# A change to a kernel

A Trainium2 kernel in raw Bass. Each change is traced through the code before it is run; then its result is given, and at the end why.

## The inputs

From the reference program:

~~~python
D_MODEL = 1024
BATCH = 1
SEQ = 512
DEPTH = 2
GRID_W = 64
CTX_LEN = 256
N_MIXERS = 2
N_A_LAYERS = (DEPTH + 1) // 2
N_B_LAYERS = DEPTH // 2
CHUNK = 64
EPS = 1e-6
N_MOD = 6
A_HEADS = 8
A_DK = D_MODEL // 16
A_DV = D_MODEL // 8
A_PROJ = 2 * A_HEADS * A_DK + 2 * A_HEADS * A_DV + 4 * A_HEADS
CONV_W = 5
B_HEADS = 8
B_DK = D_MODEL // B_HEADS
B_DV = D_MODEL // B_HEADS
B_PROJ = 2 * B_HEADS * B_DK + 2 * B_HEADS * B_DV
ROPE_BASE = 10000.0
N_EXPERTS = 16
EXPERT_FF = D_MODEL
CAPACITY_FACTOR = 2
DEPTH_2 = 1
MIX_WIDTH = D_MODEL
DA_HEADS = 4
DA_QK_DIM = 64
DA_V_DIM = 2 * DA_QK_DIM
DA_WIDTH = DA_HEADS * DA_V_DIM
GLA_HEADS = 4
GLA_V_DIM = 64
GLA_K_DIM = GLA_V_DIM // 2
GLA_WIDTH = GLA_HEADS * GLA_V_DIM
GLA_GATE_RANK = 16
GLA_GATE_NORM = 16.0
GLA_CHUNK = 64
POOL_WINDOWS = (2, 4, 8, 16)
POOL_GROUPS = 4
POOL_WIDTH = MIX_WIDTH - DA_WIDTH - GLA_WIDTH
POOL_GROUP_DIM = POOL_WIDTH // POOL_GROUPS
DA_Q_COLS = DA_HEADS * 2 * DA_QK_DIM
DA_V_COLS = DA_WIDTH
def setup_inputs(seed=0):
    out = dict(first_inputs(seed))
    for name, value in second_inputs(seed + 1).items():
        if name != "x":
            out[name + "_2"] = value
    return out
def setup_inputs(seed=0):
    import zlib
    import numpy as np
    out = dict(_drawn_inputs(seed))
    spreads = {}
    factors = {'norm_mix_g': 4.553,
     'norm_ffn_g': 4.888,
     'mlstm_conv_b': 8.0,
     'mlstm_igate_b': 8.0,
     'mlstm_head_norm_g': 5.833,
     'ret_group_norm_g': 8.0,
     'lambda_vecs_2': 5.166,
     'gla_gate_b_2': 5.596}
    for name, (base, spread) in spreads.items():
        noise = np.random.default_rng([zlib.crc32(name.encode()), seed]).standard_normal(out[name].shape)
        drawn = base * np.exp(spread * noise) if base else spread * noise
        out[name] = jnp.asarray(drawn.astype(out[name].dtype))
    for name, factor in factors.items():
        out[name] = (out[name] * factor).astype(out[name].dtype)
    return out
~~~

## The kernel

This version passes the check below. Parts that the changes do not touch are left out, as marked.

~~~python
from contextlib import ExitStack
import numpy as np
import concourse.bass as bass
from concourse import mybir
F32 = mybir.dt.float32
U32 = mybir.dt.uint32
ACT = mybir.ActivationFunctionType
ALU = mybir.AluOpType
AX_X = mybir.AxisListType.X
P = 128
D = 1024
KT = D // P
LAT, CTX = 512, 256
TOK = LAT + CTX
LT, CT = LAT // P, CTX // P
TT = LT + CT
# ... lines 17 to 19 left out
HEADS = 8
# ... lines 21 to 71 left out
class Kept:
    def __init__(self, nc, ctx):
        sb = lambda n, s: ctx.enter_context(nc.sbuf_tensor(n, s, F32))
# ... lines 75 to 86 left out
    def cols(self, name, n):
        at = VEC_AT[name]
        return self.vec[:, at:at + n, 0]
def square_sums(ctx, nc, K, name, parts, ready, sq=None, pairs=False):
    if sq is None:
        sq = ctx.enter_context(nc.sbuf_tensor(f"{name}_sq", [P, 2, TOK], F32))
    def squares(act, sig, c=None):
# ... lines 94 to 104 left out
        step = Steps(pool, sig["sq_summed"])
# ... lines 106 to 112 left out
class Feed:
# ... lines 114 to 116 left out
        self.first = [0]
# ... lines 118 to 123 left out
        self.sig = Signals(nc, name)
# ... lines 125 to 132 left out
    def slot(self, c):
        _, kt, cols = self.layers[self.at]
        return self.slots[:, (self.first[self.at] + c) % self.SLOTS, 0:kt * cols].rearrange("p (k n) -> p k n", k=kt)
    def fill(self, sp, free, limit=None):
        end = min(self.first[-1], self.first[self.at] + free + self.SLOTS, limit or self.first[-1])
        while self.asked < end:
            layer, c = self.place(self.asked)
            w, kt, cols = self.layers[layer]
# ... lines 141 to 150 left out
class Modulations:
    def __init__(self, nc, ctx, K, dram, sig, name, parts):
        sb = lambda n, s: ctx.enter_context(nc.sbuf_tensor(f"{name}_{n}", s, F32))
        pb = lambda n, s: ctx.enter_context(nc.psum_tensor(f"{name}_{n}", s, F32))
        self.K, self.dram, self.sig, self.parts = K, dram, sig, parts
# ... lines 156 to 159 left out
        sig = self.sig
# ... lines 161 to 174 left out
    def finish(self, dve, n):
        sig, K = self.sig, self.K
        layer, part = self.parts[n]
        dve.wait_ge(sig["ada_turned"], n + 1)
        turned = self.ps_t[:, 0:2 * P].rearrange("p (b c r) -> p c b r", b=2, c=4)
        at = VEC_AT["ada_b"] + layer * 48 + part * KT
        bias = K.vec[:, at:at + KT, 0].rearrange("p (c b) -> p c b", b=2)
        for r in range(2):
            out = K.mod[:, layer, r, part * KT:(part + 1) * KT, 0].rearrange("p (c b) -> p c b", b=2)
            ins = dve.tensor_tensor(out, turned[:, :, :, r], bias, ALU.add)
        if part in (1, 4):
            ins.then_inc(sig["ada_scale"], 1)
            dve.wait_ge(sig["ada_scale"], sum(p in (1, 4) for _, p in self.parts[:n + 1]))
            g = VEC_AT["norm_mix_g" if part == 1 else "norm_ffn_g"] + layer * KT
            for r in range(2):
                ins = dve.scalar_tensor_tensor(K.gain[:, layer, part // 3, r, :, 0],
                                               K.mod[:, layer, r, part * KT:(part + 1) * KT, 0], 1.0,
                                               K.vec[:, g:g + KT, 0], ALU.add, ALU.mult)
        ins.then_inc(sig["ada_mod"], 1)
class SideModulations(Modulations):
    PIECES = 4
    def __init__(self, nc, ctx, K, dram, sig, name, parts, room=None, blocks=None):
        sb = lambda n, s: ctx.enter_context(nc.sbuf_tensor(f"{name}_{n}", s, F32))
        self.K, self.dram, self.sig, self.parts = K, dram, sig, parts
# ... lines 199 to 209 left out
    def piece(self, pe, m):
        sig = self.sig
        n, p = m // self.PIECES, m % self.PIECES
        pe.wait_ge(sig["ada_landed"], 16 * (m + 1))
        if n >= 1 and p == 0:
            pe.wait_ge(sig["ada_mod"], n)
        for q in range(2):
            k = 2 * p + q
            for c in range(4):
                mm = pe.matmul(self.ps[32 * c:32 * c + 32, :], self.K.cond[:, k], self.w[:, q, c],
                               start=(k == 0), stop=(k == KT - 1), skip_group_check=True)
        mm.then_inc(sig["ada_piece"], 1)
# ... lines 222 to 226 left out
    def keep_row(self, dve, n):
        dve.wait_ge(self.sig["ada_piece"], self.PIECES * (n + 1))
        dve.tensor_copy(self.row[:], self.ps).then_inc(self.sig["ada_row"], 1)
class LateShift:
    CUTS = ((0, 4), (4, 6), (6, 8))
    def __init__(self, nc, K, dram, sixth, last):
        self.K, self.dram, self.sig, self.rooms = K, dram, Signals(nc, "late"), (sixth, last)
# ... lines 234 to 242 left out
        sig = self.sig
# ... lines 244 to 254 left out
    def keep_row(self, dve):
        dve.wait_ge(self.sig["product"], 1)
        dve.tensor_copy(self.row[:], self.ps).then_inc(self.sig["row"], 1)
    def finish(self, dve):
        K = self.K
        dve.wait_ge(self.sig["turned"], 1)
        turned = self.ps_t.rearrange("p (b c r) -> p c b r", b=2, c=4)
        bias = K.cols("ada_b", KT).rearrange("p (c b) -> p c b", b=2)
        for r in range(2):
            ins = dve.tensor_tensor(K.mod[:, 0, r, 0:KT, 0].rearrange("p (c b) -> p c b", b=2), turned[:, :, :, r], bias, ALU.add)
        ins.then_inc(self.sig["made"], 1)
def first_stage(nc, K, dram, prefetch):
    sig = Signals(nc, "first")
# ... lines 268 to 326 left out
def seven(nc, K, dram, name, feed, rhs, sums, evacuate, make=True, by_token=False, mods=(), room=None, on_scalar=None,
          after=None, beside=None, limit=None, norm=None):
    _, kt, cols = feed.layers[feed.at]
# ... lines 330 to 335 left out
    N = width if by_token else half
    sig = Signals(nc, name)
    beside = beside or {}
# ... lines 339 to 353 left out
    with ExitStack() as ctx:
        S = ctx.enter_context(nc.sbuf_tensor(f"{name}_s", [P, 2, 3, hk, width], F32))
        keep = ctx.enter_context(nc.sbuf_tensor(f"{name}_keep", [P, 4, N], F32))
        first, fifth, U, V = (keep[:, n] for n in range(4))
        ps = ctx.enter_context(nc.psum_tensor(f"{name}_ps", [P, 7, 512], F32))
        side = SideModulations(nc, ctx, K, dram, sig, name, mods, room) if mods else None
# ... lines 360 to 364 left out
        with nc.Block() as block:
            @block.sync
            def _(sp):
# ... lines 368 to 372 left out
                for c, (g, t) in enumerate(items):
                    if "sync_with" in beside:
                        beside["sync_with"](sp, c, lambda: sp.wait_ge(sig["product"], 7 * c))
# ... lines 376 to 442 left out
            def _(act):
                if norm:
                    norm.scalar(act)
                for c, (g, t) in enumerate(items):
# ... lines 447 to 449 left out
                    act.activation(first, bank(c, 0), ACT.Copy).then_inc(sig["kept"], 1)
# ... lines 451 to 454 left out
                    if on_scalar:
                        act.wait_ge(sig["product"], made(c, 2))
                        on_scalar(act, 2 * c, 0, half, bank(c, 0)).then_inc(sig["c11"], 1)
# ... lines 458 to 460 left out
            def _(dve):
                step = Steps(dve, sig["dve"])
                def weight_sums(g):
# ... lines 464 to 468 left out
                    dve.tensor_tensor(A(g, 1, 0), A(g, 0, 0), A(g, 1, 0), ALU.subtract).then_inc(sig["s"], 1)
                    dve.wait_ge(sig["s"], 4 * g + 1)
                    dve.tensor_tensor(s2, s1, A(g, 0, 0), ALU.subtract).then_inc(sig["s"], 1)
                    dve.wait_ge(sig["s"], 4 * g + 3)
                    dve.tensor_tensor(s4, A(g, 0, 1), s2, ALU.subtract).then_inc(sig["s"], 1)
# ... lines 474 to 477 left out
                if make:
                    dve.tensor_tensor(T1, B(0, 1), B(0, 0), ALU.subtract).then_inc(sig["t"], 1)
                if not norm:
                    weight_sums(0)
                if make:
                    dve.wait_ge(sig["t"], 1)
                    dve.tensor_tensor(T2, B(1, 1), T1, ALU.subtract).then_inc(sig["t"], 1)
                    dve.tensor_tensor(T3, B(1, 1), B(0, 1), ALU.subtract).then_inc(sig["t"], 1)
                    dve.wait_ge(sig["t"], 2)
                    dve.tensor_tensor(T4, B(1, 0), T2, ALU.subtract).then_inc(sig["t"], 1)
                if "vector" in beside:
                    beside["vector"](dve, sig)
                for c, (g, t) in enumerate(items):
# ... lines 491 to 500 left out
                    dve.tensor_tensor(U, bank(c, 3), first, ALU.add).then_inc(sig["u"], 1)
# ... lines 502 to 532 left out
def tails(K):
    return [t[:, k:k + 4, LAT:TOK] for t in (K.x, K.h) for k in (0, 4)]
def silu_behind(out, width):
    def first(act, n, a, b, psum):
        return act.activation(out[:, n, a:b], psum, ACT.Silu)
    def others(act, sig, c):
        act.wait_ge(sig["c12"], c + 1)
        act.activation(out[:, 2 * c, width // 2:width], out[:, 2 * c, width // 2:width], ACT.Silu)
        act.wait_ge(sig["c21"], c + 1)
        act.activation(out[:, 2 * c + 1, 0:width], out[:, 2 * c + 1, 0:width], ACT.Silu)
    return first, others
def add_into(out):
    return lambda dve, step, n, a, b, psum, extra: plus(dve, out[:, n, a:b], psum, extra)
# ... lines 546 to 550 left out
    def __init__(self, K, segments, gain, shift, given=False, late=None):
        self.K, self.segments, self.gain, self.shift, self.given, self.late = K, segments, gain, shift, given, late
        self.tiles = segments[-1][1] // P
    def begin(self, nc, ctx, sig, name, ps, columns):
        self.sig, self.ps, self.columns = sig, ps, columns
        sb = lambda n, s: ctx.enter_context(nc.sbuf_tensor(f"{name}_{n}", s, F32))
# ... lines 557 to 561 left out
        K, sig = self.K, self.sig
# ... lines 563 to 573 left out
        K, sig = self.K, self.sig
# ... lines 575 to 589 left out
        K, sig, n = self.K, self.sig, self.tiles
# ... lines 591 to 610 left out
        self.K, self.once = K, once
    def begin(self, nc, ctx, sig, name, ps, columns):
        self.sig, self.ps = sig, ps
        sb = lambda n, s: ctx.enter_context(nc.sbuf_tensor(f"{name}_{n}", s, F32))
# ... lines 615 to 624 left out
        K, sig = self.K, self.sig
# ... lines 626 to 630 left out
        K, sig = self.K, self.sig
        step = Steps(dve, sig["norm_dve"])
# ... lines 633 to 647 left out
def modulated_norm(K, layer, part, segments, given=False, late=None):
# ... lines 649 to 665 left out
def log_sigmoid_on_vector(dve, steps, sig, key, z, y, s, out):
    steps(dve.scalar_tensor_tensor(y, z, -1.0, z, ALU.mult, ALU.max))
    dve.sem_inc(sig[key + "_abs"], 1)
    steps(dve.tensor_scalar(s, z, 0.0, None, ALU.min))
    dve.wait_ge(sig[key + "_log"], 1)
    steps(dve.tensor_tensor(out, s, y, ALU.subtract))
def log_sigmoid_on_scalar(act, sig, key, y):
    act.wait_ge(sig[key + "_abs"], 1)
    act.activation(y, y, ACT.Exp, scale=-1.0).then_inc(sig[key + "_exp"], 1)
    act.wait_ge(sig[key + "_exp"], 1)
    act.activation(y, y, ACT.Ln, bias=1.0).then_inc(sig[key + "_log"], 1)
COPIES, HELD = 4, 6
GATE, UP, DOWN = 0, 1, 2
def route(nc, K, dram, layer, nt, streams, router, router_landed, sorting, sorting_landed, ids, shift_rows, first_gather,
# ... lines 680 to 682 left out
    sig = Signals(nc, name)
    with ExitStack() as ctx:
        sb = lambda n, s, t=F32: ctx.enter_context(nc.sbuf_tensor(f"{name}_{n}", s, t))
# ... lines 686 to 692 left out
        R = first_row[-1]
# ... lines 694 to 718 left out
        with nc.Block(no_gpsimd_drain=True) as block:
# ... lines 720 to 807 left out
            def _(dve):
# ... lines 809 to 830 left out
                dve.tensor_tensor(aff[:], aff[:], top[:].unsqueeze(2).to_broadcast([P, nt, EXPERTS]),
                                  ALU.subtract).then_inc(sig["shifted"], 1)
# ... lines 833 to 878 left out
        self.layer, self.room, self.SLOTS, self.dram = layer, room, slots, dram
        self.sig = Signals(nc, f"moe{layer}")
# ... lines 881 to 922 left out
def experts_stage(nc, K, dram, layer, segments, W):
# ... lines 924 to 934 left out
    with ExitStack() as ctx:
        sb = lambda n, s, t=F32: ctx.enter_context(nc.sbuf_tensor(f"{name}_{n}", s, t))
# ... lines 937 to 941 left out
        sig = W.sig
# ... lines 943 to 956 left out
        with ExitStack() as sub:
            sbs = lambda n, s: sub.enter_context(nc.sbuf_tensor(f"{name}_{n}", s, F32))
# ... lines 959 to 967 left out
            table = sbs("table", [P, 1])
            weigh = sbs("weigh", [P, KT, GROUP])
            ps = sub.enter_context(nc.psum_tensor(f"{name}_ps", [P, 8, 512], F32))
            sums_by_token = ps[:, 6, 0:GROUP * nt].rearrange("p (t n) -> p t n", n=GROUP)
            kept_sums = sbs("kept_sums", [P, len(streams) * P])
# ... lines 973 to 1002 left out
            with nc.Block() as block:
# ... lines 1004 to 1155 left out
                def _(dve):
# ... lines 1157 to 1192 left out
                    if not both:
                        dve.wait_ge(sig["weigh"], 1)
                        dve.tensor_tensor(weigh[:, :, 1], K.cols("final_g", KT), K.cols("final_g", KT),
# ... lines 1196 to 1253 left out
def mlstm_gates(nc, ctx, K, dram, w, landed, gate_rows, gate_tok, v, chunks):
    R = 32 + HEADS
    sb = lambda n, s: ctx.enter_context(nc.sbuf_tensor(f"gates_{n}", s, F32))
    E = chunks["E"]
    ig, fg, ya, yb, yc, lf, zero = (E[0:R, n // 2, n % 2] for n in range(7))
    weights = chunks["W"][1][0:R]
    top_in, decay = sb("top_in", [R, TT]), sb("decay", [R, TT])
# ... lines 1261 to 1278 left out
    def exponential(act, sig):
        act.preload_act_table_set("natural_log_exp_and_others")
        log_sigmoid_on_scalar(act, sig, "f", ya)
    def stabiliser(act, sig):
        act.wait_ge(sig["rows"], 1)
        for t in (weights, decay[:], gate_rows[:, 2]):
            ins = act.activation(t, t, ACT.Exp)
        ins.then_inc(sig["m_exp"], 1)
    def chain(dve, step, sig):
        for t in (ig, fg, zero):
            step(dve.memset(t, 0.0))
        for t in (gate_rows, weights, top_in[:], decay[:]):
# ... lines 1291 to 1298 left out
        log_sigmoid_on_vector(dve, step, sig, "f", fg[:], ya[:], yb[:], lf[:])
        F, g, G = ya, yb, yc
        step(dve.tensor_tensor_scan(F[:], lf[:], zero[:], 0.0, ALU.add, ALU.add))
        step(dve.tensor_tensor(g[:], ig[:], F[:], ALU.subtract))
# ... lines 1303 to 1310 left out
        for d in range(2):
# ... lines 1312 to 1317 left out
            step(dve.tensor_tensor(decay[rows], end, top_in[rows], ALU.subtract))
        step(dve.tensor_tensor(by_tile(weights[:, 0]), by_tile(gate_rows[:, 1]),
                               top_in[:].unsqueeze(2).to_broadcast([R, TT, P]), ALU.subtract))
        dve.sem_inc(sig["rows"], 1)
# ... lines 1322 to 1326 left out
    def store(pool, sig):
        pool.wait_ge(sig["m_exp"], 1)
        for d in range(2):
# ... lines 1330 to 1332 left out
            pool.dma_start(dram["decay_scratch"][to], decay[rows]).then_inc(sig["stored"], 16)
        pool.wait_ge(sig["stored"], 96)
    def load(sp, sig):
# ... lines 1336 to 1338 left out
        for i in range(2):
            sp.dma_start(chunks["decay"][A_DK * i:A_DK * (i + 1)], dram["decay_scratch"].rearrange("(n i) t -> i n t", i=2)[i:i + 1]
                           .to_broadcast([A_DK, HEADS, TT])).then_inc(chunks["sig"]["decay"], 16)
    return {"logits": logits, "turn": turn, "exponential": exponential, "stabiliser": stabiliser, "chain": chain,
            "keep_turned": keep_turned, "store": store, "load": load}
def mlstm_values(nc, K, dram, feed, qk, v, o, gate_rows, gate_tok, gate_w, gate_w_landed, chunks, o_slots):
    _, kt, cols = feed.layers[feed.at]
    pairs = feed.chunks() * TT // 2
    BUFFERS = 3
    sig = Signals(nc, "v")
# ... lines 1349 to 1353 left out
    with ExitStack() as ctx:
        gates = mlstm_gates(nc, ctx, K, dram, gate_w, gate_w_landed, gate_rows, gate_tok, v, chunks)
        side = SideModulations(nc, ctx, K, dram, sig, "v", [(0, 4), (0, 5)],
# ... lines 1357 to 1359 left out
        with nc.Block() as block:
            @block.sync
            def _(sp):
                sp.dma_start(chunks["mask"][:], dram["mask"]).then_inc(chunks["sig"]["mask"], 16)
                feed.fill(sp, 0, feed.first[feed.at + 1])
                for m in range(4):
                    side.load(sp, m)
                sp.wait_ge(sig["pair_done"], TT // 2)
                sp.dma_start(o_slots[0], dram["mlstm_o"][0]).then_inc(chunks["sig"]["o_landed_0"], 16)
                side.load(sp, 4)
                gates["load"](sp, sig)
                side.load(sp, 5)
# ... lines 1372 to 1374 left out
                for m in range(6, 8):
                    side.load(sp, m)
# ... lines 1377 to 1381 left out
            def _(pe):
                gates["logits"](pe, sig)
                for u in range(pairs):
# ... lines 1385 to 1393 left out
                    if u in pieces:
                        side.piece(pe, pieces[u])
                    if u == TURN:
                        gates["turn"](pe, sig)
                    if u in turns:
                        side.turn(pe, turns[u])
            @block.scalar
            def _(act):
                gates["exponential"](act, sig)
                for u in range(pairs):
# ... lines 1404 to 1412 left out
                    if u == SILU:
                        act.wait_ge(sig["conv"], 2 * (CONV_W + 1))
                        conv_silu(K, qk, act, KT // 2 - 1)
                        act.preload_act_table_set("natural_log_exp_and_others")
            @block.vector
            def _(dve):
                gates["chain"](dve, Steps(dve, sig["dve"]), sig)
                convolve(K, qk, conv, dve, sig, KT // 2 - 1)
                side.keep_row(dve, 0)
                gates["keep_turned"](dve, sig)
                side.finish(dve, 0)
# ... lines 1424 to 1427 left out
                side.keep_row(dve, 1)
                side.finish(dve, 1)
# ... lines 1430 to 1432 left out
def convolve(K, qk, conv, dve, sig, c, before=0):
# ... lines 1434 to 1457 left out
    sig = chunks["sig"]
# ... lines 1459 to 1470 left out
    sig, E = chunks["sig"], chunks["E"]
# ... lines 1472 to 1478 left out
    sig, W = chunks["sig"], chunks["W"]
# ... lines 1480 to 1483 left out
def mlstm_attention(nc, K, dram, qk, v, o, gate_room, gate_tok, feed, o_slots, chunks):
    sig, E, W, decay = (chunks[n] for n in ("sig", "E", "W", "decay"))
# ... lines 1486 to 1489 left out
    with ExitStack() as ctx:
        sb = lambda n, s: ctx.enter_context(nc.sbuf_tensor(f"mlstm_{n}", s, F32))
# ... lines 1492 to 1516 left out
        with nc.Block() as block:
            @block.sync
            def _(sp):
# ... lines 1520 to 1529 left out
                for c in range(2):
                    sp.wait_ge(sig["o_made"], 4 * (c + 3))
                    feed.fill(sp, 0, feed.first[feed.at] + c + 1)
            @block.tensor
            def _(pe):
# ... lines 1535 to 1567 left out
                def o_piece(u):
                    part, (n, piece) = u % 2, divmod(u, 4)
                    a = piece // 2 * (TOK // 2)
# ... lines 1571 to 1641 left out
            def _(act):
                def first(h, q):
# ... lines 1644 to 1647 left out
                    ins.then_inc(sig["first"], 1)
# ... lines 1649 to 1665 left out
                def sigmoids(a, b):
                    act.wait_ge(sig["o_kept"], 2 * b)
                    act.activation(o[:, a:b], o[:, a:b], ACT.Sigmoid).then_inc(sig["o_gates"], b - a)
                    act.preload_act_table_set("natural_log_exp_and_others")
# ... lines 1670 to 1672 left out
                for h in range(HEADS + 1):
# ... lines 1674 to 1678 left out
                    if h < HEADS:
                        first(h, 0)
# ... lines 1681 to 1686 left out
                    if h < HEADS:
                        first(h, 1)
# ... lines 1689 to 1694 left out
                    if h < HEADS:
                        first(h, 2)
# ... lines 1697 to 1702 left out
            def _(dve):
                step = Steps(dve, sig["dve"])
                def weigh(h):
# ... lines 1706 to 1712 left out
                    dve.sem_inc(sig["used"], 1)
                def scale_k(p):
# ... lines 1715 to 1723 left out
                    dve.sem_inc(sig["used"], 1)
                def grow(p, s):
# ... lines 1726 to 1731 left out
                    for d in range(2):
# ... lines 1733 to 1736 left out
                        else:
                            t = ORDER[d][s]
                            ins = dve.scalar_tensor_tensor(new, state[:, p % 2, d, s - 1], decay[:, PAIRS * d + p, t:t + 1], u,
# ... lines 1740 to 1749 left out
                def second(h, q):
                    n = unit(h, q)
                    dve.wait_ge(sig["r"], n + 1)
                    dve.wait_ge(sig["first"], n + 1)
# ... lines 1754 to 1768 left out
                dve.wait_ge(sig["decay"], 32)
# ... lines 1770 to 1804 left out
def mlstm_layer(nc, K, dram, W):
    with ExitStack() as ctx:
        sb = lambda n, s: ctx.enter_context(nc.sbuf_tensor(n, s, F32))
# ... lines 1808 to 1815 left out
        feed = Feed(nc, ctx, "feed_m", [(dram[n], KT, CHUNK_COLS) for n in ("mlstm_qk", "mlstm_v", "mlstm_w_out")],
                    slots.rearrange("p (s n) -> p s n", s=Feed.SLOTS))
# ... lines 1818 to 1820 left out
        with ExitStack() as sub:
            sbs = lambda n, s: sub.enter_context(nc.sbuf_tensor(f"mlstm_{n}", s, F32))
            even = gate_room[:].rearrange("p a t -> p (a t)")[:, 0:2 * TOK].rearrange("p (d t) -> p d t", d=2)
            chunks = {"sig": Signals(nc, "mlstm"), "E": sbs("e", [P, 4, 2, TOK]), "W": [even, sbs("w", [P, 2, TOK])],
                      "zeroed": W.sig["zeroed"], "mask": sbs("mask", [P, 2, P]), "decay": sbs("decay", [P, HEADS, TT])}
# ... lines 1826 to 1830 left out
        seven(nc, K, dram, "mout", feed, o, halves, add_gated(K, 0, 0), mods=[(1, 0), (1, 1)],
              beside=dict(sums_beside(ctx, nc, K, "mout", TOK), sync_with=W.load_beside))
        feed.release()
def mlstm_projections(nc, K, dram, feed, qk, v, o, gate_room, gate_w, gate_w_landed):
    with ExitStack() as ctx:
# ... lines 1836 to 1842 left out
        with ExitStack() as early:
# ... lines 1844 to 1869 left out
            seven(nc, K, dram, "qk", feed, K.h, halves, evacuate, mods=[(0, 2), (0, 3)], after=convolve_now,
                  norm=modulated_norm(K, 0, 0, BOTH, given=True, late=late),
                  beside={"scalar": silu, "vector": clear, "sync": load_gates})
            late.sig.release()
class Rope:
    def __init__(self, nc, ctx, dram, v):
        sb = lambda n, s: ctx.enter_context(nc.sbuf_tensor(f"rope_{n}", s, F32))
        self.dram = dram
# ... lines 1878 to 1885 left out
    def turn(self, dve, sig, x, u):
        step = Steps(dve, sig["rope"], 3 * u)
# ... lines 1888 to 1905 left out
    def load_q(self, q):
        def work(pool, sig):
            self.swap(pool, sig, q)
            pool.wait_ge(sig["means"], 1)
            for tt in range(TT):
                pool.tensor_tensor(self.by_head[:, tt], self.by_head[:, tt],
                                   self.mean[:, tt].unsqueeze(2).to_broadcast([P, HEADS, DV]), ALU.subtract)
        return work
    def turn_q(self, q):
        def work(dve, sig, c):
            if c == 0:
                dve.tensor_reduce(self.mean[:], self.by_head, AX_X, ALU.add).then_inc(sig["added"], 1)
                dve.wait_ge(sig["added"], 1)
                dve.tensor_scalar(self.mean[:], self.mean[:], 1.0 / DV, None, ALU.mult).then_inc(sig["means"], 1)
            elif c < 3:
                self.turn(dve, sig, q, c - 1)
        return work
RETENTION_ROOMS = (HEADS * LAT, TT * D, HEADS * LAT, HEADS * TOK, Feed.SLOTS * KT * CHUNK_COLS)
def retention_layer(nc, K, dram, W):
    SCALE = DV ** -0.5
    NL, NC = 7 * P, 5 * P
    with ExitStack() as ctx:
        sb = lambda n, s: ctx.enter_context(nc.sbuf_tensor(f"ret_{n}", s, F32))
        q, v, g, k, slots = words_of(W.room, *RETENTION_ROOMS)
        feed = Feed(nc, ctx, "feed_r", [(dram[n], KT, CHUNK_COLS) for n in ("ret_k", "ret_v", "ret_q", "ret_g", "ret_w_out")],
                    slots.rearrange("p (s n) -> p s n", s=Feed.SLOTS))
# ... lines 1932 to 1934 left out
        flat = lambda t: t[:].rearrange("p h t -> p (h t)")
        halves = four_sums((flat(q), 2, TOK // 2), (flat(g), 2, TOK // 2))
        seven(nc, K, dram, "rk", feed, K.h, halves, add_into(k),
              norm=modulated_norm(K, 1, 0, BOTH, given=True))
        def evacuate_v(dve, step, tt, c, psum, extra):
# ... lines 1940 to 1952 stand in the diff
            idle = feed.slots[:, 2:4].rearrange("p s n -> p (s n)")
            tables, at = [], 0
            for width in (NL, NL, NL, NC, NC):
# ... lines 1956 to 1962 stand in the diff
            sq, rstd = sbs("sq", [P, LAT]), sbs("rstd", [P, LAT])
            ps_s = sub.enter_context(nc.psum_tensor("ret_pss", [P, 4, 512], F32))
            ps_y = sub.enter_context(nc.psum_tensor("ret_psy", [P, 2, 512], F32))
            ps_n = sub.enter_context(nc.psum_tensor("ret_psn", [P, 512], F32))
            side = SideModulations(nc, sub, K, dram, sig, "ret", [(1, 2), (1, 3), (1, 4), (1, 5)],
                                   blocks=K.x[:, :, LAT:TOK].rearrange("p (q c) n -> p q c n", q=2))
            with nc.Block() as block:
                @block.sync
                def _(sp):
                    for t, n in ((later, "later"), (sooner, "sooner"), (once, "once"), (ctx_f, "ctx_f"), (ctx_b, "ctx_b")):
                        sp.dma_start(t, dram[n]).then_inc(sig[n], 16)
                    for m in range(2 * HEADS):
                        side.load(sp, m)
                @block.tensor
                def _(pe):
                    def mix(h):
                        pe.wait_ge(sig["weighted"], TT * (h + 1))
                        if h >= 2:
                            pe.wait_ge(sig["copied"], h - 1)
                        for j in range(TT):
                            mm = pe.matmul(ps_y[:, h % 2], v[:, j, h * DV:(h + 1) * DV], prob[:, h % 2, j],
                                           start=(j == 0), stop=(j == TT - 1))
                        mm.then_inc(sig["mixed"], 1)
                    def sum_squares(h):
                        pe.wait_ge(sig["squared"], h + 1)
                        if h >= 1:
                            pe.wait_ge(sig["root"], h)
# ... lines 1990 to 1996 stand in the diff
                            u = h * TT + j
                            if u >= 4:
# ... lines 1999 to 2017 stand in the diff
                            act.wait_ge(sig["summed"], h)
                        act.activation(sq[:], ps_y[:, h % 2], ACT.Square).then_inc(sig["squared"], 1)
                    def root(h):
                        act.wait_ge(sig["summed"], h + 1)
                        if h >= 1:
# ... lines 2023 to 2026 left out
                    for h in range(HEADS):
# ... lines 2028 to 2031 left out
                        act.activation(lat_w[:], later, ACT.Copy, scale=logg[:, h:h + 1]).then_inc(sig["lat_later"], 1)
# ... lines 2033 to 2037 left out
                        act.activation(ctx_w[:], ctx_f, ACT.Exp, scale=logg[:, h:h + 1])
                        act.activation(ctx_x[:], ctx_b, ACT.Exp,
                                       scale=logg[:, HEADS + h:HEADS + h + 1]).then_inc(sig["ctx_exp"], 1)
                        if h >= 2:
                            root(h - 2)
                        if h >= 1:
                            square(h - 1)
                    root(HEADS - 2)
                    square(HEADS - 1)
                    root(HEADS - 1)
# ... lines 2048 to 2055 stand in the diff
                                                      ALU.mult))
                        dve.sem_inc(sig["copied"], 1)
                    def normalise(h):
                        dve.wait_ge(sig["root"], h + 1)
                        step(dve.tensor_tensor(y[:, h], y[:, h], rstd[:], ALU.mult))
                        dve.sem_inc(sig["normed"], 1)
                    for h in range(HEADS):
# ... lines 2063 to 2065 left out
                        step(dve.scalar_tensor_tensor(lat_w[:], sooner, logg[:, HEADS + h:HEADS + h + 1], lat_w[:],
                                                      ALU.mult, ALU.add))
                        dve.sem_inc(sig["lat_log"], 1)
# ... lines 2069 to 2073 left out
                            dve.wait_ge(sig["mixed"], h - 1)
                        for j in range(TT):
                            if j == LT:
                                dve.wait_ge(sig["ctx_exp"], h + 1)
                                step(dve.tensor_tensor(ctx_w[:], ctx_w[:], ctx_x[:], ALU.add))
                            dve.wait_ge(sig["scores"], h * TT + j + 1)
# ... lines 2080 to 2097 stand in the diff
              beside=dict(sums_beside(ctx, nc, K, "rout", LAT), sync_with=W.load_beside))
        feed.release()
def hybrid_tables(nc, ctx, dram, mixed):
    sb = lambda n, s: ctx.enter_context(nc.sbuf_tensor(f"hyt_{n}", s, F32))
    NB = 5 * P
    T = {"w_lr": sb("w_lr", [P, KT, 32]), "gla_gate_w": sb("gate_w", [P, P]), "keep": sb("keep", [P, LAT]),
# ... lines 2104 to 2121 left out
def hybrid_mixers(nc, K, dram, feed, f, v, mixed, T, sig):
    H, C, PAD = DA_HEADS, GLA_CHUNK, 16
    N, W, NB = LAT // C, GLA_HEADS * GLA_DV, 5 * P
    units = [(h, i) for h in range(H) for i in (range(LT) if h < H - 1 else reversed(range(LT)))]
    NUM = len(units)
    with ExitStack() as ctx:
        sb = lambda n, s: ctx.enter_context(nc.sbuf_tensor(f"hym_{n}", s, F32))
# ... lines 2129 to 2134 left out
        b, to_end, decay = sb("b", [P, LAT]), sb("to_end", [P, LAT]), sb("decay", [P, N])
# ... lines 2136 to 2149 left out
        with nc.Block() as block:
            @block.sync
            def _(sp):
# ... lines 2153 to 2159 left out
                for c in range(3):
                    if feed.asked < feed.first[-1]:
# ... lines 2162 to 2164 left out
            def _(pe):
# ... lines 2166 to 2205 left out
                def mix(u):
                    h, i = units[u]
                    pe.wait_ge(sig["turned_out"], u + 1)
                    pe.wait_ge(sig["v"], LT * (h // 2 + 1))
                    if u % LT == 0 and h >= 1:
                        pe.wait_ge(sig["out"], h)
                    to = ps[:, 7, i * P:(i + 1) * P] if u < NUM - 1 else ps[:, 2, 0:P]
                    for j in range(i + 1):
                        mm = pe.matmul(to, v[:, j, h * P:(h + 1) * P], wt[:, u % 2, j], start=(j == 0), stop=(j == i))
                    mm.then_inc(sig["mixed"], 1)
# ... lines 2216 to 2328 left out
                for u in range(NUM + 2):
# ... lines 2330 to 2363 left out
                    if u >= 2:
                        mix(u - 2)
# ... lines 2366 to 2376 left out
            def _(act):
# ... lines 2378 to 2432 left out
                act.preload_act_table_set("natural_log_exp_and_others")
# ... lines 2434 to 2451 left out
                for u in range(NUM):
# ... lines 2453 to 2460 left out
                    if u == 3:
# ... lines 2462 to 2465 left out
                        act.activation(decay[:], by_chunk(b)[:, :, C - 1], ACT.Exp).then_inc(sig["linear_exp"], 1)
# ... lines 2467 to 2495 left out
            def _(dve):
# ... lines 2497 to 2502 left out
                def decays():
                    step(dve.tensor_tensor_scan(b[:], T["keep"][:], z[:], 0.0, ALU.mult, ALU.add))
                    dve.tensor_tensor(by_chunk(to_end), by_chunk(b)[:, :, C - 1:C].to_broadcast([P, N, C]), by_chunk(b),
                                      ALU.subtract).then_inc(sig["decays"], 1)
# ... lines 2507 to 2516 left out
                def grow(n):
                    dve.wait_ge(sig["outer"], n + 1)
                    dve.tensor_tensor(grown[:, n % 2], ps[:, (n + 1) % 2, 0:W], T["heads"][:], ALU.mult).then_inc(sig["grown"], 1)
                    if n + 1 < N:
                        dve.wait_ge(sig["grown"], n + 1)
                        step(dve.scalar_tensor_tensor(state(n + 1), state(n), decay[:, n:n + 1], grown[:, n % 2],
# ... lines 2523 to 2531 left out
                lv = K.cols("lambda_vecs", 4 * DA_QK).rearrange("p (a b c) -> p a b c", a=2, b=2)
# ... lines 2533 to 2545 left out
                step(dve.tensor_tensor(lam2[:], lam[:, 1:2], lam[:, 0:1], ALU.subtract))
                step(dve.tensor_scalar(lam2[:], lam2[:], LAM_INIT, None, ALU.subtract))
# ... lines 2548 to 2557 left out
                for u, (h, i) in enumerate(units):
# ... lines 2559 to 2589 left out
                    elif u == 10:
                        grow(7)
                        dve.sem_inc(sig["states"], 1)
# ... lines 2593 to 2610 left out
            def _(pool):
# ... lines 2612 to 2625 left out
                for g in range(4):
# ... lines 2627 to 2630 left out
                    step(pool.tensor_tensor(ub[rows, g // 2, PAD:], sums[rows, g // 2, PAD:], f[rows, 12 + g // 2], ALU.subtract))
                pool.sem_inc(sig["pooled"], 1)
        feed.done()
def hybrid_block(nc, K, dram, out):
# ... lines 2635 to 2639 left out
    latents = K.h[:, :, 0:LAT]
    with ExitStack() as ctx:
        feed = Feed(nc, ctx, "feed_h", [(dram[n], KT, CHUNK_COLS) for n in ("hy_in", "hy_v", "hy_w_out")])
# ... lines 2643 to 2646 left out
        sig = Signals(nc, "hym")
# ... lines 2648 to 2651 left out
        seven(nc, K, dram, "hin", feed, latents, tails(K), add_into(f), after=finish_x, norm=DoubleNorm(K, once),
              beside={"gpsimd": lambda pool, _: tables["load"](pool, sig)})
        hybrid_mixers(nc, K, dram, feed, f, v, mixed, tables, sig)
        sig.release()
        seven(nc, K, dram, "hout", feed, mixed, tails(K), add, beside=sums_beside(ctx, nc, K, "hout", LAT))
# ... lines 2657 to 2659 left out
    with ExitStack() as ctx:
        feed = Feed(nc, ctx, "feed_f", [(dram["ffn_gate"], KT, CHUNK_COLS), (dram["ffn_up"], KT, CHUNK_COLS),
                                        (dram["ffn_down"], FT, P)])
        ff = ctx.enter_context(nc.sbuf_tensor("ff", [P, FT, LAT], F32))
        product = ctx.enter_context(nc.sbuf_tensor("ff_product", [P, 4, LAT // 2], F32))
        first, others = silu_behind(ff, LAT)
        seven(nc, K, dram, "ffg", feed, latents, tails(K), add_into(ff), on_scalar=first, beside={"scalar": others},
# ... lines 2667 to 2674 left out
        seven(nc, K, dram, "ffu", feed, latents, tails(K), multiply, make=False)
# ... lines 2676 to 2683 left out
        with ExitStack() as sub:
# ... lines 2685 to 2687 left out
            seven(nc, K, dram, "ffd", feed, ff, [T1[:], T2, ff[:, 0:HF, LAT // 2:LAT], T4], add, beside={"scalar": store})
        feed.release()
def program(nc, dram, out):
    with ExitStack() as ctx:
        K = Kept(nc, ctx)
        with nc.sbuf_tensor("room0", [P, sum(MLSTM_ROOMS)], F32) as room:
            W = Experts(nc, K, dram, 0, room[:], 13)
            mlstm_layer(nc, K, dram, W)
            experts_stage(nc, K, dram, 0, BOTH, W)
        with nc.sbuf_tensor("room1", [P, sum(RETENTION_ROOMS)], F32) as room:
            W = Experts(nc, K, dram, 1, room[:], 15)
# ... lines 2699 to 2762 left out
def chunked(w, cols=CHUNK_COLS):
    k, n = w.shape
    return w.reshape(k // P, P, n // cols, cols).transpose(2, 1, 0, 3)
def lay_out(i):
# ... lines 2767 to 2777 left out
    vectors = {
# ... lines 2779 to 2786 left out
        "decay_logit": everywhere(i["ret_decay_logit"]), "ig_b": gate_bias(i["mlstm_igate_b"]),
# ... lines 2788 to 2820 left out
def kernel(**inputs):
# ... lines 2822 to 2825 left out
    dram = {n: nc.dram_tensor(f"in_{n}", v.shape, F32, kind="ExternalInput").ap() for n, v in arrays.items()}
    for layer in range(DEPTH):
        for n in ("h_rows", "acc") if layer == 0 else ("h_rows",):
            dram[f"{n}{layer}"] = nc.dram_tensor(f"{n}{layer}", (4 * (TOK if layer == 0 else LAT), D // 4), F32).ap()
    dram["bias_scratch"] = nc.dram_tensor("bias_scratch", (DA_HEADS, 5 * P), F32).ap()
    for n, words in (("top", TOK), ("weight", TOK), ("decay", TT)):
# ... lines 2832 to 2837 left out
~~~

## The check

Each version is built for the chip and then run in the instruction-level simulator with its race detector on. The run must end, and the outputs must be finite and agree with the reference within bounds. A version can fail by a data race, a semaphore race, a deadlock, NaN or inf, wrong values, a read of memory that it has not written, or a refusal by the build. The simulator fills memory that was never written with NaN and refuses most reads of bytes that still belong to an earlier tile.

## Change 1, to the kernel above

~~~diff
--- before.py
+++ after.py
@@ -1940,13 +1940,33 @@
             return plus(dve, v[:, tt, c * CHUNK_COLS:(c + 1) * CHUNK_COLS], psum, extra)
         seven(nc, K, dram, "rv", feed, K.h, halves, evacuate_v, make=False, by_token=True)
         latents = K.h[:, :, 0:LAT]
+        logg, la, lb = (sb(n, [P, 16]) for n in ("logg", "la", "lb"))
         with ExitStack() as sub:
             rope = Rope(nc, sub, dram, v)
             seven(nc, K, dram, "rq", feed, latents, tails(K), add_into(q), after=rope.turn_k(k),
                   beside={"gpsimd": rope.load_k(k)})
             first, others = silu_behind(g, LAT)
-            seven(nc, K, dram, "rg", feed, latents, tails(K), add_into(g), make=False, on_scalar=first, after=rope.turn_q(q),
-                  beside={"gpsimd": rope.load_q(q), "scalar": others}, limit=feed.first[4] + 2)
+            turn_q = rope.turn_q(q)
+            decay = K.cols("decay_logit", 16)
+            def decay_logs(dve, sig, c):
+                turn_q(dve, sig, c)
+                if c == 0:
+                    dve.wait_ge(sig["g_exp"], 1)
+                    dve.tensor_scalar(lb[:], decay, 0.0, None, ALU.min).then_inc(sig["g_min"], 1)
+                if c == 1:
+                    dve.wait_ge(sig["g_log"], 1)
+                    dve.wait_ge(sig["g_min"], 1)
+                    dve.tensor_tensor(logg[:], lb[:], la[:], ALU.subtract)
+            def size_of_decay(dve, sig):
+                dve.scalar_tensor_tensor(la[:], decay, -1.0, decay, ALU.mult, ALU.max).then_inc(sig["g_abs"], 1)
+            def gates_and_decay(act, sig, c):
+                others(act, sig, c)
+                if c == 0:
+                    act.preload_act_table_set("natural_log_exp_and_others")
+                    log_sigmoid_on_scalar(act, sig, "g", la[:])
+            seven(nc, K, dram, "rg", feed, latents, tails(K), add_into(g), make=False, on_scalar=first, after=decay_logs,
+                  beside={"gpsimd": rope.load_q(q), "scalar": gates_and_decay, "vector": size_of_decay},
+                  limit=feed.first[4] + 2)
         sig = Signals(nc, "ret")
         with ExitStack() as sub:
             sbs = lambda n, s: sub.enter_context(nc.sbuf_tensor(f"reta_{n}", s, F32))
@@ -1956,7 +1976,6 @@
                 tables.append(idle[:, at:at + width])
                 at += width
             later, sooner, once, ctx_f, ctx_b = tables
-            logg, la, lb = (sbs(n, [P, 16]) for n in ("logg", "la", "lb"))
             lat_w, ctx_w = sbs("lat_w", [P, NL]), sbs("ctx_w", [P, NC])
             ctx_x = sbs("ctx_x", [P, NC])
             prob = sbs("prob", [P, 2, TT, LAT])
@@ -1990,7 +2009,7 @@
                         pe.matmul(ps_n[:], K.ones[:], sq[:], start=True, stop=True).then_inc(sig["summed"], 1)
                     for h in range(HEADS):
                         if h >= 2:
-                            if h % 2 == 0:
+                            if h % 2:
                                 side.turn(pe, h // 2 - 1)
                             sum_squares(h - 2)
                         for j in range(TT):
@@ -1999,19 +2018,20 @@
                                 pe.wait_ge(sig["weighted"], u - 3)
                             pe.matmul(ps_s[:, u % 4], k[:, h, j * P:(j + 1) * P], q[:, h], start=True,
                                       stop=True).then_inc(sig["scores"], 1)
-                        side.piece(pe, 2 * h)
-                        if h >= 1:
+                        if h == 0:
+                            side.piece(pe, 0)
+                        else:
+                            side.piece(pe, 2 * h - 1)
                             mix(h - 1)
-                        side.piece(pe, 2 * h + 1)
+                            side.piece(pe, 2 * h)
                     sum_squares(HEADS - 2)
+                    side.piece(pe, 2 * HEADS - 1)
+                    mix(HEADS - 1)
                     side.turn(pe, HEADS // 2 - 1)
-                    mix(HEADS - 1)
                     sum_squares(HEADS - 1)
                 @block.scalar
                 def _(act):
                     act.preload_act_table_set("natural_log_exp_and_others")
-                    log_sigmoid_on_scalar(act, sig, "g", la[:])
-                    act.wait_ge(sig["logg"], 1)
                     def square(h):
                         act.wait_ge(sig["mixed"], h + 1)
                         if h >= 1:
@@ -2048,8 +2068,6 @@
                 @block.vector
                 def _(dve):
                     step = Steps(dve, sig["dve"])
-                    log_sigmoid_on_vector(dve, step, sig, "g", K.cols("decay_logit", 16), la[:], lb[:], logg[:])
-                    dve.sem_inc(sig["logg"], 1)
                     def gate(h):
                         dve.wait_ge(sig["squared"], h + 1)
                         step(dve.scalar_tensor_tensor(y[:, h], ps_y[:, h % 2], K.col("ret_gn_g", h), g[:, h], ALU.mult,
@@ -2080,18 +2098,19 @@
                             w = lat_w[:, (3 - j) * P:(3 - j) * P + LAT] if j < LT else ctx_w[:, (5 - j) * P:(5 - j) * P + LAT]
                             dve.scalar_tensor_tensor(prob[:, h % 2, j], ps_s[:, (h * TT + j) % 4], SCALE, w, ALU.mult,
                                                      ALU.mult).then_inc(sig["weighted"], 1)
-                            if j == 2 and h >= 2 and h % 2 == 0:
+                            if j == 2 and h >= 3 and h % 2:
                                 side.finish(dve, h // 2 - 1)
                         dve.wait_ge(sig["weighted"], TT * (h + 1))
                         if h >= 2:
                             normalise(h - 2)
                         if h >= 1:
                             gate(h - 1)
-                        if h % 2:
-                            side.keep_row(dve, h // 2)
-                    side.finish(dve, HEADS // 2 - 1)
+                        if h >= 2 and h % 2 == 0:
+                            side.keep_row(dve, h // 2 - 1)
+                    side.keep_row(dve, HEADS // 2 - 1)
                     normalise(HEADS - 2)
                     gate(HEADS - 1)
+                    side.finish(dve, HEADS // 2 - 1)
                     normalise(HEADS - 1)
         sig.release()
         seven(nc, K, dram, "rout", feed, y, four_sums((flat(k), 4, LAT // 2)), add_gated(K, 1, 0),
~~~

### Trace

1. The diff, hunk by hunk.
 - Hunk 1: `logg, la, lb` ([P, 16] F32) move up to the layer's stack `ctx`. The log-sigmoid of `decay_logit` moves into the "rg" pass, with semaphores `g_abs`, `g_exp`, `g_log`, `g_min` and hooks `decay_logs`, `size_of_decay`, `gates_and_decay`.
 - Hunk 2: the old allocation goes.
 - Hunk 3: `side.turn(pe, h // 2 - 1)` moves from even h to odd h.
 - Hunk 4: the pieces become 0 at h=0, then `2h-1` and `2h` around `mix(h-1)`. Piece 15 comes before `mix(7)`, with the last `turn` after it. Scalar loses its log-sigmoid and the `logg` wait.
 - Hunk 5: Vector loses its log-sigmoid and the `logg` increment.
 - Hunk 6: `finish` moves to odd h >= 3. `keep_row` moves to even h >= 2, and the last ones go to the tail.

2. Space and names. Three tiles of 16 floats are 192 bytes per partition, now also live during "rq"/"rg" setup. Growth is that small, so no sum is formed. `sb` in this function takes `(n, s)` and prefixes `ret_`; three names `ret_logg`, `ret_la`, `ret_lb` follow. No printed tile has those names.

3. Does the "rg" arithmetic have its data? `size_of_decay` writes `la = max(-z, z)` with two SBUF tensor inputs that are one and the same tensor, all 128 partitions, so there is no quadrant mismatch. Scalar waits `g_abs` >= 1, writes exp, waits `g_exp` >= 1, writes Ln and increments `g_log`. Vector writes `lb = min(z, 0)` with `g_min`, then at c=1 waits `g_log` and `g_min` before `logg = lb - la`. Every read in this chain has a wait on its writer's completion increment. The values are `min(z,0) - log(1+exp(-|z|))`, the same formula as `log_sigmoid_on_vector`.

4. Hook signatures: `beside["vector"](dve, sig)` fits `size_of_decay(dve, sig)`. `turn_q` is called as `(dve, sig, c)` and is forwarded the same way. The scalar hook `others(act, sig, c)` is wrapped with equal arguments.

5. Can the new waits of "rg" lock? At c=0 Scalar runs `others`, waiting `c12` >= 1 and `c21` >= 1, before it reaches exp. Vector waits `g_exp` in `decay_logs` at c=0. That is safe if Vector issues the c=0 evacuations before `after`. The call to `after` and those increments stand in lines left out, so this point stays unsettled. `logg` carries no increment, and its readers are in the next Block. How a Block's end orders them is not printed either.

6. Now the side pieces in the "ret" block. `piece(pe, m)` has `n, p = m // 4, m % 4` and, for `n >= 1 and p == 0`, `pe.wait_ge(sig["ada_mod"], n)`. So piece 4 needs `ada_mod` >= 1, piece 8 needs 2 and piece 12 needs 3. `ada_mod` is incremented only at the end of `finish`, once per n, and `finish(n)` starts with `dve.wait_ge(sig["ada_turned"], n + 1)`. The turn itself is a PE action, `side.turn(pe, n)`.

7. PE order by hand in the new version.
 - h=0: 6 scores, piece 0.
 - h=1: scores to 12, piece 1, mix(0), piece 2.
 - h=2: `if h % 2` is false, so no turn. sum_squares(0), scores to 18, piece 3, mix(1), then `side.piece(pe, 2 * h)`, which is piece 4.
 - h=3: turn(0), since 3 // 2 - 1 = 0.
 Piece 4 therefore comes before turn(0) in the PE's program.

8. Is there any other way for `ada_mod` to reach 1 by then? Vector calls `side.finish(dve, h // 2 - 1)` under `j == 2 and h >= 3 and h % 2`, first at h=3, n=0. No other `finish` runs before the tail. The old order put turn(0) at the top of PE's h=2 and finish(0) at Vector's h=2, j=2, while piece 4 came after that h's scores. In the new order the turn is one head later, and piece 4 is still in h=2.

9. What the other engines do while PE stands at piece 4.
 - Vector at h=2 gets scores 13 to 18, all issued. It then runs normalise(0), gate(1) and `keep_row(0)`, which needs `ada_piece` >= 4, met by piece 3. At h=3, j=0 it waits `scores` >= 19.
 - Score 19 would be issued by PE at h=3, behind piece 4.
 - Even reaching finish(0) would need `ada_turned` >= 1 from turn(0), also behind piece 4.
 - Scalar's square(2) needs `mixed` >= 3, from mix(2) at PE's h=3, so it stops too.
 - Sync only loads `side` weights and raises nothing that PE waits for here except `ada_landed`.
 The cycle is PE piece 4 -> `ada_mod` -> Vector finish(0) -> `ada_turned` -> PE turn(0), which is behind piece 4. No schedule breaks it, since a wait holds its own queue.

10. Could the counter already be above zero? `sig = Signals(nc, "ret")` is made after the "rg" pass, and the "rg" pass has no `mods`. The passing code relied on the same counts: piece 4 waited for finish(0) of this very block. A leftover value would have to come from the unseen `Signals` code, and nothing printed suggests one.

11. The remaining places, briefly. The tail: piece 15, mix(7), turn(3) after `keep_row(3)` is reached at Vector's tail, which needs `ada_piece` >= 16. That order closes on its own, but it is never reached. In the middle, piece 8 (h=4) would meet turn(1) only at h=5, and piece 12 (h=6) turn(2) only at h=7, so the same fault recurs.

12. Weighing. The arithmetic move to "rg" is ordered by its semaphores as far as it is printed. The reordered side pieces put the accumulation start of part 1 ahead of the transpose of part 0 that `finish(0)` waits for, and its own wait then holds the PE for ever at h=2. This is certain on every schedule. The unsettled points of step 5 are only possible faults, and one of them would be a lock as well. The forecast is a deadlock in the retention block.

Verdict before the run: it deadlocks (chance of passing: 3 in 100).

### Result

The version deadlocked.

~~~text
DeadlockException: Deadlock detected!
simulate(): machine quiescent with 47 timeline(s) still parked — deadlock:
  core 0 I-11630: parked on SemWait { wait: SyncWait { sync_type: semaphore, id: 197, ant_name: Some("ret_ada_piece"), wait_mode: sem_ge_imm, wait_value: Some(5), wait_reg: None }, receive_overhead_ns: 0 }
  core 0 I-11739: parked on SemWait { wait: SyncWait { sync_type: semaphore, id: 176, ant_name: Some("ret_ada_mod"), wait_mode: sem_ge_imm, wait_value: Some(1), wait_reg: None }, receive_overhead_ns: 29 }
  core 0 I-12028: parked on SemWait { wait: SyncWait { sync_type: semaphore, id: 175, ant_name: Some("ret_summed"), wait_mode: sem_ge_imm, wait_value: Some(2), wait_reg: None }, receive_overhead_ns: 4 }
[cut]
~~~

## Trying a fix

Steps 6 to 8 found it. `ret_ada_mod` >= 1 is PE's wait in piece 4; `ret_summed` >= 2 is Scalar's in `root(1)`; `ret_ada_piece` >= 5 is likely Sync's load. The list is cut. Piece 4n must follow `turn(n - 1)`, keeping the odd-head turns.

~~~diff
--- before.py
+++ after.py
@@ -2019,11 +2019,10 @@
                             pe.matmul(ps_s[:, u % 4], k[:, h, j * P:(j + 1) * P], q[:, h], start=True,
                                       stop=True).then_inc(sig["scores"], 1)
-                        if h == 0:
-                            side.piece(pe, 0)
-                        else:
+                        if h >= 1:
+                            side.piece(pe, 2 * h - 2)
+                            mix(h - 1)
                             side.piece(pe, 2 * h - 1)
-                            mix(h - 1)
-                            side.piece(pe, 2 * h)
                     sum_squares(HEADS - 2)
+                    side.piece(pe, 2 * HEADS - 2)
                     side.piece(pe, 2 * HEADS - 1)
                     mix(HEADS - 1)
~~~

Pieces 4, 8 and 12 now run at heads 3, 5 and 7, behind turns 0, 1 and 2. Vector reaches each matching `finish` after three scores that PE has already issued. Pieces 3, 7 and 11 precede their `keep_row`; pieces 14 and 15 precede the last one. All sixteen remain in order. The stop inside `ret` suggests "rg" had completed. A hidden race over `logg` or in left-out side code remains the smaller risk. Chance of passing: 88 in 100.

The patched version passed the check.

The run confirms that pieces 4, 8 and 12 can wait behind turns 0, 1 and 2, and no race over `logg` showed; the patched version was not run on a chip. The patch cures the deadlock and keeps the odd-head turns. It gives up the piece in head 0 and puts two before `mix(7)`. Moving only those three pieces one head later would also serve by the order of the code, untested.

## Why change 1 failed

A wait holds every later instruction of its in-order queue, so neither what satisfies it, nor anything that this depends on through other queues, may stand behind it there. This follows from the code, and the message confirms it. Before the change `turn(n - 1)` stood at the top of the head whose later `piece(pe, 2 * h)` waited for it. A chip would hang the same way (not run), as the Trainium skill's page on hangs names unsatisfiable semaphore waits as a cause.

The trace in hindsight. The forecast was right. Steps 6 to 8 decided it, with step 9's cycle. Step 9 is false in one place: "Scalar's square(2) needs `mixed` >= 3, from mix(2) at PE's h=3, so it stops too." At Scalar's h=3 `root(h - 2)` runs first, so Scalar stops there and never reaches square(2). The cycle is unaffected. Step 8 is also false where it says "No other `finish` runs before the tail": the same line runs finish(1) at h=5 and finish(2) at h=7. Both come after finish(0), so the forecast does not change.

Step 5 rested on left-out lines. Its doubts about the "rg" hooks and the readers of `logg` are settled for the simulator: the patched version keeps those lines unchanged and passes. Step 10's doubt about a leftover count is settled by the message, which shows the wait for 1 unmet.

To carry over. When pieces, turns and finishes of a multi-part accumulation are moved between loop trips, write out each queue's order by trip. Where the first piece of part n waits for `finish(n - 1)`, check that `turn(n - 1)` precedes that piece on PE, that nothing else which Vector needs before that finish stands behind the piece, and that all pieces of part n-1 precede that turn.
